# A change to a kernel

A Trainium2 kernel in Tile. Each change is traced through the code before it is run; then its result is given, and at the end why.

## The inputs

From the reference program:

~~~python
D_MODEL = 2048
BATCH = 1
SEQ = 256
DEPTH = 1
PLE_DIM = 256
D_FF = ((8 * D_MODEL // 3 + 255) // 256) * 256
MIX_WIDTH = D_MODEL
GDN_HEAD_DIM = 128
GDN_WIDTH = MIX_WIDTH // 2
GDN_HEADS = GDN_WIDTH // GDN_HEAD_DIM
SSM_HEAD_DIM = 64
SSM_WIDTH = MIX_WIDTH - GDN_WIDTH
SSM_HEADS = SSM_WIDTH // SSM_HEAD_DIM
SSM_GROUPS = 2
SSM_STATE = 128
CONV_K = 4
CHUNK = 64
EPS = 1e-6
GDN_QKV_DIM = 3 * GDN_WIDTH
SSM_XBC_DIM = SSM_WIDTH + 2 * SSM_GROUPS * SSM_STATE
IN_SIZES = (GDN_QKV_DIM, GDN_WIDTH, GDN_HEADS, GDN_HEADS, SSM_WIDTH, SSM_XBC_DIM, SSM_HEADS)
IN_DIM = sum(IN_SIZES)
IN_SPLITS = tuple(int(s) for s in np.cumsum(IN_SIZES)[:-1])
kernel_name = 'hybrid_gdn_ssd_macaron_block'
~~~

The reference program's inputs, by name, type and shape:

~~~text
x: float32 [1, 256, 2048]
p: float32 [1, 1, 256, 256]
ffn1_norm: float32 [1, 2048]
ffn1_w_gate: float32 [1, 2048, 5632]
ffn1_w_up: float32 [1, 2048, 5632]
ffn1_w_down: float32 [1, 5632, 2048]
mix_norm: float32 [1, 2048]
w_in: float32 [1, 2048, 6688]
gdn_conv_w: float32 [1, 4, 3072]
gdn_a_log: float32 [1, 8]
gdn_dt_bias: float32 [1, 8]
gdn_out_norm: float32 [1, 128]
ssm_conv_w: float32 [1, 4, 1536]
ssm_conv_b: float32 [1, 1536]
ssm_a_log: float32 [1, 16]
ssm_dt_bias: float32 [1, 16]
ssm_d: float32 [1, 16]
ssm_out_norm: float32 [1, 1024]
w_out: float32 [1, 2048, 2048]
ffn2_norm: float32 [1, 2048]
ffn2_w_gate: float32 [1, 2048, 5632]
ffn2_w_up: float32 [1, 2048, 5632]
ffn2_w_down: float32 [1, 5632, 2048]
ple_norm: float32 [1, 2048]
ple_w_gate: float32 [1, 2048, 2048]
ple_w_proj: float32 [1, 256, 2048]
ple_post_norm: float32 [1, 2048]
final_norm: float32 [2048]
~~~

## The kernel

This version passes the check below. Parts that the changes do not touch are left out, as marked.

~~~python
from contextlib import ExitStack
import numpy as np
import concourse.bass as bass
import concourse.tile as tile
from concourse import mybir
from concourse._compat import with_exitstack
F32 = mybir.dt.float32
F32R = mybir.dt.float32r
AF = mybir.ActivationFunctionType
ALU = mybir.AluOpType
PSUM = bass.MemoryType.PSUM
P = 128
PIECE = 1024
T = 256
D = 2048
KD = D // P
F = 5632
NF = F // P
HF = NF // 2
# ... lines 20 to 22 left out
EPS = 1e-6
BIG = -1e30
PARAMS = [
    ("ffn1", 16), ("mix", 16), ("ffn2", 16), ("ple", 16), ("post", 16), ("final", 16),
    ("gconv", 96), ("sconv", 48), ("sbias", 12), ("snorm", 8), ("gnorm", 1), ("sd", 8),
# ... lines 28 to 30 left out
_o = 0
for _n, _c in PARAMS:
# ... lines 33 to 47 stand in the diff
    nc = tc.nc
    act, dve, pool, pe = nc.scalar, nc.vector, nc.gpsimd, nc.tensor
    cp = ctx.enter_context(tc.tile_pool(name="cp", bufs=1))
    rawp = ctx.enter_context(tc.tile_pool(name="rawp", bufs=3))
    hip = ctx.enter_context(tc.tile_pool(name="hip", bufs=4))
# ... lines 53 to 60 stand in the diff
    part = cp.tile([P, NPAR], F32, name="part")
    cont = cp.tile([P, NCON], F32, name="cont")
    ones = cp.tile([P, P], F32, name="ones")
# ... lines 64 to 85 stand in the diff
        hi = hip.tile([P, PIECE], F32R, tag="hi", name="hi")[:, :n]
        lo = lop.tile([P, PIECE], F32R, tag="lo", name="lo")[:, :n]
        act.copy(hi, src)
        dve.tensor_tensor(out=lo, in0=src, in1=hi.bitcast(F32), op=ALU.subtract)
        return hi.rearrange("p (k m) -> p k m", m=P), lo.rearrange("p (k m) -> p k m", m=P)
    def chain(ps, hi, lo, ah, al, ks, first=True, last=True):
        for i, (w, k) in enumerate(ks):
# ... lines 93 to 109 stand in the diff
        act.activation(xh[:, k, :], hT[:, k, :], AF.Copy, scale=w)
        dve.scalar_tensor_tensor(out=xl[:, k, :], in0=hT[:, k, :], scalar=w, in1=xh[:, k, :].bitcast(F32),
                                 op0=ALU.mult, op1=ALU.subtract)
    def sumsq(acc, src, first):
        if first:
            act.activation(acc, src, AF.Square)
            return
        sq = tp.tile([P, 2, T], F32, tag="sq", name="sq", bufs=1)
        act.activation(sq, src, AF.Square)
        pool.tensor_tensor(out=acc, in0=acc, in1=sq, op=ALU.add)
    def rsq(m, n, name):
        y = small.tile([P, n], F32, tag=f"rsq{n}", name=name)
        pool.tensor_tensor(out=y, in0=m, in1=mhalf[:, :n], op=ALU.pow)
        t = small.tile([P, n], F32, tag=f"rsqt{n}", name=name + "t")
        dve.tensor_tensor(out=t, in0=y, in1=y, op=ALU.mult)
        dve.scalar_tensor_tensor(out=t, in0=t, scalar=-0.5, in1=m, op0=ALU.mult, op1=ALU.mult)
        dve.scalar_tensor_tensor(out=y, in0=t, scalar=1.5, in1=y, op0=ALU.add, op1=ALU.mult)
# ... lines 127 to 169 stand in the diff
                    act.activation(s, t, AF.Silu)
                    dve.tensor_tensor(out=s, in0=u, in1=s, op=ALU.mult)
                    act.copy(hh[:, f:f + 2, :], s)
                    dve.tensor_tensor(out=hl[:, f:f + 2, :], in0=s, in1=hh[:, f:f + 2, :].bitcast(F32),
                                      op=ALU.subtract)
                for o in range(0, KD, 2):
                    ps = mm_bank("d")
                    for j in range(2):
                        product(ps[:, j, :], [wd[half, o + j, q] for q in range(2)], hh, hl, list(range(HF)))
                    t = ft.tile([P, 2, T], F32, tag="t", name="t")
                    dve.tensor_tensor(out=t, in0=ps, in1=over(rh, 2), op=ALU.mult)
                    dve.tensor_tensor(out=hT[:, o:o + 2, :], in0=hT[:, o:o + 2, :], in1=t, op=ALU.add)
                    if half == 1:
                        split_x(o, next_name)
                        split_x(o + 1, next_name)
                        sumsq(new, hT[:, o:o + 2, :], o == 0)
        return new
    acc = new_acc()
    for k in range(KD):
# ... lines 189 to 202 stand in the diff
        dve.tensor_scalar(gcw, pv("gconv").rearrange("p (t k) -> p t k", k=4), 0.5, None, op0=ALU.mult)
        scw = mp.tile([P, 12, 4], F32, name="scw")
        dve.tensor_scalar(scw, pv("sconv").rearrange("p (t k) -> p t k", k=4), 0.5, None, op0=ALU.mult)
        scb = mp.tile([P, 12], F32, name="scb")
        dve.tensor_scalar(scb, pv("sbias"), 0.5, None, op0=ALU.mult)
        raw = load(wnar)
        ps = mm_bank("nar")
        for k in range(0, KD, 8):
# ... lines 211 to 218 left out
        sT = tp.tile([P, 2, T], F32, tag="sq", name="sT", bufs=1)[0:32, 0, :]
        dve.tensor_tensor(out=sT, in0=ps[0:32, 0, :], in1=r[0:32, :], op=ALU.mult)
        ps = mx_bank("scp")
# ... lines 222 to 225 left out
        sp = mp.tile([P, 2, 24], F32, name="sp")
# ... lines 227 to 231 left out
        act.activation(s1, s1, AF.Exp, scale=-1.0)
# ... lines 233 to 237 left out
        for n in (15, 13, 11, 9, 7, 5, 3):
            dve.scalar_tensor_tensor(out=s3, in0=s3, scalar=2.0 / n, in1=s2, op0=ALU.add, op1=ALU.mult)
        dve.scalar_tensor_tensor(out=s3, in0=s3, scalar=2.0, in1=s1, op0=ALU.add, op1=ALU.mult)
        dve.scalar_tensor_tensor(out=sp, in0=sp, scalar=0.0, in1=s3, op0=ALU.max, op1=ALU.add)
# ... lines 242 to 283 stand in the diff
                else:
                    act.activation(u[:, j, :], cin[:, j, 0:T], AF.Identity, bias=cb[:, j:j + 1],
                                   scale=cw[:, j, 0:1])
# ... lines 287 to 298 stand in the diff
            return t
# ... lines 300 to 423 stand in the diff
            dve.tensor_tensor(out=rq2, in0=rq2, in1=so, op=ALU.mult)
            dve.tensor_scalar(rq2, rq2, EPS, None, op0=ALU.add)
            ro = rsq(rq2, 4, "ro")
# ... lines 427 to 471 stand in the diff
                    pe.transpose(ps[:, (2 * c + j) * P:(2 * c + j + 1) * P], XS[:, j, c * P:(c + 1) * P], ident)
            xd = m2.tile([P, 2, 4, 64], F32, tag="xd", name="xd", bufs=1)
            for c in range(2):
                dve.tensor_tensor(out=xd[:, c], in0=ps[:, c * T:(c + 1) * T].rearrange("p (h v) -> p h v", h=4),
                                  in1=dt[:, c, h0:h0 + 4].unsqueeze(2).to_broadcast([P, 4, 64]), op=ALU.mult)
# ... lines 477 to 507 stand in the diff
            dve.tensor_tensor(out=er, in0=ps[:, 0:T].rearrange("p (j l) -> p j l", j=2), in1=er, op=ALU.mult)
            for j in range(2):
                t = 2 * i + j
# ... lines 511 to 538 stand in the diff
            ps = mm_bank("wo")
            for j in range(2):
                product(ps[:, j, :], [wout[o + j]], oh, ol, order)
            dve.tensor_tensor(out=hT[:, o:o + 2, :], in0=hT[:, o:o + 2, :], in1=ps, op=ALU.add)
# ... lines 543 to 559 stand in the diff
            for o in range(0, 8, 2):
                if o % 4 == 0:
                    hi, lo = split(raw[:, o * 2 * P:(o + 4) * 2 * P])
                ps = mm_bank("pj")
                for j in range(2):
                    chain(ps[:, j, :], hi, lo, ph, pl, [(2 * (o % 4 + j) + k, k) for k in range(2)])
# ... lines 566 to 596 stand in the diff
    return np.ascontiguousarray(a[tiles]).reshape(len(tiles), P, k)
def _down(w):
    a = w.reshape(2, 2, QF, P, KD, P).transpose(0, 4, 1, 3, 2, 5)
    return np.ascontiguousarray(a).reshape(2, KD, 2, P, QF * P)
def _up(g, u):
    both = np.stack([_columns(g, list(range(NF))), _columns(u, list(range(NF)))], axis=1)
# ... lines 603 to 605 left out
def kernel(**inputs):
# ... lines 607 to 612 left out
    gdn = []
# ... lines 614 to 651 left out
    for name, arr in arrays.items():
        arr = np.ascontiguousarray(arr)
        feeds[f"in_{name}"] = arr
        args.append(nc.dram_tensor(f"in_{name}", arr.shape, mybir.dt.from_np(arr.dtype), kind="ExternalInput").ap())
    args.append(nc.dram_tensor("out_T", (P, KD, T), F32, kind="ExternalOutput").ap())
# ... lines 657 to 661 left out
~~~

## The check

Each version is built for the chip and then run in the instruction-level simulator with its race detector on. The run must end, and the outputs must be finite and agree with the reference within bounds. A version can fail by a data race, a semaphore race, a deadlock, NaN or inf, wrong values, a read of memory that it has not written, or a refusal by the build. The simulator fills memory that was never written with NaN and refuses most reads of bytes that still belong to an earlier tile. Tile gives a tile its slot at its first write; tiles of one tag take their slots in the order in which the code first writes them, while other ready work may be reordered; a deadlock over slots is found when the kernel is built. The race detector takes semaphore waits and drains, with what follows from them, as order. Queue order serves between TensorE's matmuls and transposes, except in the row-tile case below; on another engine it does not order a compute instruction's write after an earlier compute instruction's read, whatever the distance. It also counts as data races, when nothing orders them, two engines on one PSUM bank and 32-partition quadrant, reads included; two matmuls from different row tiles of one tiling mode into one bank and quadrant; and two Pool instructions in which different Q7 cores both read or both write the same 16 partitions, the cores being counted from each operand's start partition. A wait on an engine's compute instruction covers its earlier compute instructions. Most reads of SBUF or PSUM bytes last written under another tensor's name are refused, padding included.

## Change 1, to the kernel above

~~~diff
--- before.py
+++ after.py
@@ -33,15 +33,18 @@
     POFF[_n] = (_o, _c)
     _o += _c
 NPAR = _o
-LEVELS = [1, 2, 4, 8, 16, 32, 64]
-NCON = P * (3 + len(LEVELS) + 1)
+BS = 16
+LEVELS = [16, 32, 64]
+WAIT = 6
+NCON = P * (3 + len(LEVELS))
+PER = BS * P + BS
+NSC = 4 * (P // BS) * PER
 def constant_pack():
     i = np.arange(P)
     r, c = i[:, None], i[None, :]
     parts = [r == c, r <= c, np.where(r <= c, 0.0, BIG)]
     for s in LEVELS:
         parts.append((r // (2 * s) == c // (2 * s)) & ((r // s) % 2 == 1) & ((c // s) % 2 == 0))
-    parts.append(parts[3].T)
     return np.concatenate([np.asarray(a, np.float32) for a in parts], axis=1)
 @with_exitstack
 def tile_hybrid_block(ctx, tc, xT, pT, con, par, wgu1, wd1, wnar, win, wout, wgu2, wd2, wproj, wple, outT):
@@ -53,8 +56,8 @@
     lop = ctx.enter_context(tc.tile_pool(name="lop", bufs=4))
     small = ctx.enter_context(tc.tile_pool(name="small", bufs=2))
     tp = ctx.enter_context(tc.tile_pool(name="tp", bufs=2))
-    psm = ctx.enter_context(tc.tile_pool(name="psm", bufs=5, space=PSUM))
-    psx = ctx.enter_context(tc.tile_pool(name="psx", bufs=3, space=PSUM))
+    psm = ctx.enter_context(tc.tile_pool(name="psm", bufs=4, space=PSUM))
+    psx = ctx.enter_context(tc.tile_pool(name="psx", bufs=4, space=PSUM))
     hT = cp.tile([P, KD, T], F32, name="hT")
     xh = cp.tile([P, KD, T], F32R, name="xh")
     xl = cp.tile([P, KD, T], F32R, name="xl")
@@ -64,22 +67,18 @@
     pool.memset(ones, 1.0)
     ident, upper, cmask = (cont[:, i * P:(i + 1) * P] for i in range(3))
     lmask = {s: cont[:, (3 + i) * P:(4 + i) * P] for i, s in enumerate(LEVELS)}
-    lmask_t = cont[:, (3 + len(LEVELS)) * P:(4 + len(LEVELS)) * P]
     def pv(name):
         o, c = POFF[name]
         return part[:, o:o + c]
     def over(ap, n):
-        return ap.unsqueeze(1).to_broadcast([P, n, ap.shape[-1]])
+        return ap.unsqueeze(1).to_broadcast([ap.shape[0], n, ap.shape[-1]])
     def mm_bank(name):
         return psm.tile([P, 2, T], F32, tag="mm", name=name)
     def mx_bank(name):
         return psx.tile([P, 512], F32, tag="mx", name=name)
-    def load(src, pieces=1):
-        n = src.shape[-1]
+    def load(src):
         raw = rawp.tile([P, 2048], F32, tag="raw", name="raw")
-        st = n // pieces
-        for i in range(pieces):
-            nc.sync.dma_start(raw[:, i * st:(i + 1) * st], src[:, i * st:(i + 1) * st])
+        nc.sync.dma_start(raw[:, :src.shape[-1]], src)
         return raw
     def split(src):
         n = src.shape[-1]
@@ -93,17 +92,25 @@
             pe.matmul(ps, hi[:, w, :], ah[:, k, :], start=first and i == 0, stop=False)
             pe.matmul(ps, hi[:, w, :], al[:, k, :], start=False, stop=False)
             pe.matmul(ps, lo[:, w, :], ah[:, k, :], start=False, stop=last and i == len(ks) - 1)
-    def product(ps, srcs, ah, al, ks, pieces=1):
+    def product(ps, srcs, ah, al, ks, step=PIECE // P):
         done, total = 0, len(ks)
         for src in srcs:
-            raw = load(src, pieces)
-            n = src.shape[-1] // P
-            st = PIECE // P
-            for w in range(0, n, st):
-                m = min(st, n - w)
+            raw = first.pop() if first else load(src)
+            n = total // len(srcs)
+            for w in range(0, n, step):
+                m = min(step, n - w)
                 hi, lo = split(raw[:, w * P:(w + m) * P])
                 chain(ps, hi, lo, ah, al, [(i, ks[done + i]) for i in range(m)], done == 0, done + m == total)
                 done += m
+                tick()
+    side = []
+    def tick():
+        for g in list(side):
+            if next(g, g) is g:
+                side.remove(g)
+    def drain(gens):
+        while any(g in side for g in gens):
+            tick()
     full = list(range(KD))
     def split_x(k, wname):
         w = pv(wname)[:, k:k + 1]
@@ -127,43 +134,48 @@
         return y
     mhalf = cp.tile([P, 16], F32, name="mhalf")
     pool.memset(mhalf, -0.5)
-    def token_rstd(acc, width, name):
-        ps = mx_bank(name + "ps")
-        for c in range(2):
-            for j in range(2):
-                pe.matmul(ps[:, c:c + 1], acc[:, j, c * P:(c + 1) * P], ones[:, 0:1], start=j == 0, stop=j == 1)
+    def row_rstd(squares, width, name):
         m = small.tile([P, 2], F32, tag="rm", name=name + "m")
-        dve.tensor_scalar(m, ps[:, 0:2], 1.0 / width, EPS, op0=ALU.mult, op1=ALU.add)
-        return rsq(m, 2, name)
-    def row_rstd(acc, width, name):
-        y = token_rstd(acc, width, name)
+        banks = [mx_bank(f"{name}{c}") for c in range(2)]
+        for i, sq in enumerate(squares):
+            for c, ps in enumerate(banks):
+                pe.matmul(ps[:, 0:1], sq[:, c * P:(c + 1) * P], ones[:, 0:1], start=i == 0,
+                          stop=i == len(squares) - 1)
+        for c, ps in enumerate(banks):
+            dve.tensor_scalar(m[:, c:c + 1], ps[:, 0:1], 1.0 / width, EPS, op0=ALU.mult, op1=ALU.add)
+        y = rsq(m, 2, name)
         ps = mx_bank(name + "row")
         for c in range(2):
             pe.matmul(ps[:, c * P:(c + 1) * P], y[:, c:c + 1].to_broadcast([P, P]), ident, start=True, stop=True)
         return ps[:, :T]
+    def halves(acc):
+        return [acc[:, 0, :], acc[:, 1, :]]
     def new_acc():
         return tp.tile([P, 2, T], F32, tag="acc", name="acc")
     nc.scalar.dma_start(part, par)
+    nc.scalar.dma_start(cont[:, :P], con[:, :P])
+    raw = rawp.tile([P, 2048], F32, tag="raw", name="raw")
     for k in range(0, KD, 4):
-        nc.gpsimd.dma_start(hT[:, k:k + 4, :], xT[:, k:k + 4, :])
-    nc.scalar.dma_start(cont, con)
-    def ffn(wgu, wd, wname, acc, next_name, first_pieces=1):
+        nc.sync.dma_start(hT[:, k:k + 4, :], xT[:, k:k + 4, :])
+        nc.sync.dma_start(raw[:, k * P:(k + 4) * P], wgu1[0, 0, :, k * P:(k + 4) * P])
+    first = [raw]
+    def ffn(wgu, wd, acc, next_name):
         with tc.tile_pool(name="hid", bufs=1) as hp, tc.tile_pool(name="ft", bufs=2) as ft:
             hh = hp.tile([P, HF, T], F32R, name="hh")
             hl = hp.tile([P, HF, T], F32R, name="hl")
             r = hp.tile([P, T], F32, name="r")
             rh = hp.tile([P, T], F32, name="rh")
-            row = row_rstd(acc, D, "ffn")
-            dve.tensor_copy(r, row)
-            act.mul(rh, row, 0.5)
             new = new_acc()
             for half in range(2):
                 for f in range(0, HF, 2):
                     g, u = mm_bank("g"), mm_bank("u")
                     for j in range(2):
                         for b, ps in ((0, g), (1, u)):
-                            product(ps[:, j, :], [wgu[half * HF + f + j, b]], xh, xl, full, first_pieces)
-                            first_pieces = 1
+                            product(ps[:, j, :], [wgu[half * HF + f + j, b]], xh, xl, full, 4 if first else 8)
+                    if half == 0 and f == 0:
+                        row = row_rstd(halves(acc), D, "ffn")
+                        dve.tensor_copy(r, row)
+                        act.mul(rh, row, 0.5)
                     t = ft.tile([P, 2, T], F32, tag="t", name="t")
                     s = ft.tile([P, 2, T], F32, tag="s", name="s")
                     dve.tensor_tensor(out=t, in0=g, in1=over(r, 2), op=ALU.mult)
@@ -189,14 +201,16 @@
         split_x(k, "ffn1")
         if k % 2:
             sumsq(acc, hT[:, k - 1:k + 1, :], k == 1)
-    acc = ffn(wgu1, wd1, "ffn1", acc, "mix", 4)
+    acc = ffn(wgu1, wd1, acc, "mix")
+    nc.gpsimd.dma_start(cont[:, P:], con[:, P:])
     with ExitStack() as mix:
         mp = mix.enter_context(tc.tile_pool(name="mp", bufs=1))
         m2 = mix.enter_context(tc.tile_pool(name="m2", bufs=2))
         oT = mp.tile([P, GH, T], F32, name="oT")
+        yT = mp.tile([P, 8, T], F32, name="yT")
         r = mp.tile([P, T], F32, name="r")
         rh = mp.tile([P, T], F32, name="rh")
-        row = row_rstd(acc, D, "mix")
+        row = row_rstd(halves(acc), D, "mix")
         dve.tensor_copy(r, row)
         act.mul(rh, row, 0.5)
         gcw = mp.tile([P, 24, 4], F32, name="gcw")
@@ -242,42 +256,43 @@
         dt = sp[:, :, 8:24]
         ea = mp.tile([P, 24], F32, name="ea")
         act.activation(ea, pv("alog"), AF.Exp)
-        gl = mp.tile([P, 2, 24], F32, name="gl")
-        dve.scalar_tensor_tensor(out=gl, in0=sp, scalar=-1.0, in1=over(ea, 2), op0=ALU.mult, op1=ALU.mult)
+        gl = mp.tile([P, 2, 32], F32, name="gl")
+        pool.memset(gl[:, :, 24:32], 0.0)
+        dve.scalar_tensor_tensor(out=gl[:, :, 0:24], in0=sp, scalar=-1.0, in1=over(ea, 2), op0=ALU.mult, op1=ALU.mult)
         beta = mp.tile([P, 2, GH], F32, name="beta")
         act.activation(beta, sc[:, :, 24:32], AF.Exp, scale=-1.0)
         dve.tensor_scalar(beta, beta, 1.0, None, op0=ALU.add)
         dve.reciprocal(beta, beta)
         ps = mx_bank("gcp")
-        pe.matmul(ps[:, 0:48], upper, gl.rearrange("p c n -> p (c n)"), start=True, stop=True)
-        pe.matmul(ps[:, 48:72], ones, gl[:, 0, :], start=True, stop=True)
+        pe.matmul(ps[:, 0:64], upper, gl.rearrange("p c n -> p (c n)"), start=True, stop=True)
+        pe.matmul(ps[:, 64:88], ones, gl[:, 0, 0:24], start=True, stop=True)
         gc = mp.tile([P, 2, 24], F32, name="gc")
-        dve.tensor_copy(gc, ps[:, 0:48].rearrange("p (c n) -> p c n", c=2))
+        dve.tensor_copy(gc, ps[:, 0:64].rearrange("p (c n) -> p c n", c=2)[:, :, 0:24])
+        dte = mp.tile([P, 24], F32, name="dte")
+        dve.tensor_tensor(out=dte, in0=ps[:, 64:88], in1=gc[:, 0, :], op=ALU.subtract)
+        act.activation(dte, dte, AF.Exp)
         ngc = mp.tile([P, 2, 24], F32, name="ngc")
         dve.tensor_scalar(ngc, gc, -1.0, None, op0=ALU.mult)
+        ps = mx_bank("gct")
+        pe.matmul(ps[0:64, 0:P], gl.rearrange("p c n -> p (c n)"), upper, start=True, stop=True)
+        gct = m2.tile([64, P], F32, tag="gct", name="gct", bufs=1)
+        dve.tensor_copy(gct, ps[0:64, 0:P])
+        rows = tc.dram_tile([2, 32, P], F32, name="rows")
+        nc.gpsimd.dma_start(rows.rearrange("c n i -> (c n) i"), gct)
         egc = mp.tile([P, GH], F32, name="egc")
         act.activation(egc, gc[:, 1, 0:GH], AF.Exp)
         negc = mp.tile([P, GH], F32, name="negc")
         dve.tensor_scalar(negc, egc, -1.0, None, op0=ALU.mult)
-        dte = mp.tile([P, 24], F32, name="dte")
-        dve.tensor_tensor(out=dte, in0=ps[:, 48:72], in1=gc[:, 0, :], op=ALU.subtract)
-        act.activation(dte, dte, AF.Exp)
-        cins = []
-        for i in range(2):
-            t = mp.tile([P, 2, T + 3], F32, name=f"cin{i}")
-            pool.memset(t[:, :, 0:3], 0.0)
-            cins.append(t)
-        turn = [0]
+        cin = mp.tile([P, 2, T + 3], F32, name="cin")
+        pool.memset(cin[:, :, 0:3], 0.0)
         def project(w0):
             ps = mm_bank("p")
             for j in range(2):
                 product(ps[:, j, :], [win[w0 + j]], xh, xl, full)
             return ps
         def conv_silu(ps, cw, cb, outs):
-            cin = cins[turn[0] % 2]
-            turn[0] += 1
             dve.tensor_tensor(out=cin[:, :, 3:], in0=ps, in1=over(r, 2), op=ALU.mult)
-            u = m2.tile([P, 2, T], F32, tag="u", name="u")
+            u = m2.tile([P, 2, T], F32, tag="u", name="u", bufs=1)
             for j in range(2):
                 if cb is None:
                     act.activation(u[:, j, :], cin[:, j, 0:T], AF.Copy, scale=cw[:, j, 0:1])
@@ -287,12 +302,12 @@
                 for k in range(1, 4):
                     dve.scalar_tensor_tensor(out=u[:, j, :], in0=cin[:, j, k:k + T], scalar=cw[:, j, k:k + 1],
                                              in1=u[:, j, :], op0=ALU.mult, op1=ALU.add)
-            th = m2.tile([P, 2, T], F32, tag="th", name="th")
+            th = m2.tile([P, 2, T], F32, tag="th", name="th", bufs=1)
             act.activation(th, u, AF.Tanh)
             dve.scalar_tensor_tensor(out=outs, in0=th, scalar=1.0, in1=u, op0=ALU.add, op1=ALU.mult)
         def silu_gate(ps):
-            t = m2.tile([P, 2, T], F32, tag="u", name="zt")
-            th = m2.tile([P, 2, T], F32, tag="th", name="zth")
+            t = m2.tile([P, 2, T], F32, tag="u", name="zt", bufs=1)
+            th = m2.tile([P, 2, T], F32, tag="th", name="zth", bufs=1)
             dve.tensor_tensor(out=t, in0=ps, in1=over(rh, 2), op=ALU.mult)
             act.activation(th, t, AF.Tanh)
             dve.scalar_tensor_tensor(out=t, in0=th, scalar=1.0, in1=t, op0=ALU.add, op1=ALU.mult)
@@ -300,124 +315,154 @@
         def split_o(k, src, n):
             act.copy(oh[:, k:k + n, :], src)
             dve.tensor_tensor(out=ol[:, k:k + n, :], in0=src, in1=oh[:, k:k + n, :].bitcast(F32), op=ALU.subtract)
-        def decay(cols, c, name):
-            ps = mx_bank(name)
-            n = len(cols)
-            for m, (cc, col) in enumerate(cols):
-                pe.matmul(ps[:, m * P:(m + 1) * P], gl[:, cc, col:col + 1].to_broadcast([P, P]), upper,
-                          start=True, stop=True)
-            d = m2.tile([P, n, P], F32, tag="dec", name=name + "d")
-            dve.tensor_tensor(out=d, in0=ps.rearrange("p (n i) -> p n i", i=P), in1=over(cmask, n), op=ALU.add)
-            for m, (cc, col) in enumerate(cols):
-                act.activation(d[:, m, :], d[:, m, :], AF.Exp, bias=ngc[:, cc, col:col + 1])
+        def decay(src, c, name):
+            d = m2.tile([P, 4, P], F32, tag="dec", name=name)
+            nc.gpsimd.dma_start(d.rearrange("p (c n) i -> p c n i", c=src.shape[0]),
+                                src.unsqueeze(0).to_broadcast([P, *src.shape]))
+            pool.tensor_tensor(out=d, in0=d, in1=over(cmask, 4), op=ALU.add)
+            for m in range(4):
+                act.activation(d[:, m, :], d[:, m, :], AF.Exp, bias=c[m])
             return d
+        blocks = [[tc.dram_tile([NSC], F32, name=f"blk{n}{i}") for n in "lxy"] for i in range(2)]
+        def whole(t):
+            return t.rearrange("(m x) -> m x", x=NSC // 4)[:, 0:P * P].rearrange("m (p f) -> p m f", f=P)
+        def diagonal(t):
+            return t.rearrange("(b x) -> b x", x=PER)[:, :BS * P].rearrange("b (i s) -> b i s", s=P)[:, :, 0:BS]
+        zero = m2.tile([P, 4, P], F32, tag="dec", name="zero")
+        pool.memset(zero, 0.0)
+        for bl in blocks:
+            for t in bl[1:]:
+                nc.gpsimd.dma_start(whole(t), zero)
+        NB = 4 * (P // BS)
         def gdn_pair(i, KQ, V):
             h0 = 2 * i
             mats = [(c, hh) for c in range(2) for hh in range(2)]
             tok = [slice(c * P, (c + 1) * P) for c in range(2)]
-            ps = mx_bank("ss")
-            for kq in range(2):
-                sq = m2.tile([P, 2, T], F32, tag="th", name="ksq")
-                act.activation(sq, KQ[:, :, kq, :], AF.Square)
-                for m, (c, hh) in enumerate(mats):
-                    pe.matmul(ps[:, kq * 4 + m:kq * 4 + m + 1], sq[:, hh, tok[c]], ones[:, 0:1],
-                              start=True, stop=True)
+            d = decay(rows[:, h0:h0 + 2, :], [ngc[:, c, h0 + hh:h0 + hh + 1] for c, hh in mats], "gd")
+            sq = tp.tile([P, 2, T], F32, tag="sq", name="ksq", bufs=1)
+            act.activation(sq, KQ[:, :, 1, :], AF.Square)
+            yield
             ss = g2.tile([P, 8], F32, tag="ss", name="ss")
-            dve.tensor_scalar(ss, ps[:, 0:8], EPS, None, op0=ALU.add)
-            rs = rsq(ss, 8, "rs")
-            irk = g2.tile([P, 4], F32, tag="irk", name="irk")
-            dve.tensor_tensor(out=irk, in0=ss[:, 0:4], in1=rs[:, 0:4], op=ALU.mult)
-            rq = g2.tile([P, 4], F32, tag="rq", name="rq")
-            dve.tensor_scalar(rq, rs[:, 4:8], float(P) ** -0.5, None, op0=ALU.mult)
-            c1 = g2.tile([P, 4], F32, tag="c1", name="c1")
-            dve.tensor_tensor(out=c1, in0=rs[:, 0:4], in1=rs[:, 0:4], op=ALU.mult)
-            dve.tensor_tensor(out=c1.rearrange("p (c h) -> p c h", c=2), in0=c1.rearrange("p (c h) -> p c h", c=2),
-                              in1=beta[:, :, h0:h0 + 2], op=ALU.mult)
-            kdw = g2.tile([P, 2], F32, tag="kdw", name="kdw")
-            dve.tensor_tensor(out=kdw, in0=c1[:, 0:2], in1=dte[:, h0:h0 + 2], op=ALU.mult)
-            d = decay([(c, h0 + hh) for c, hh in mats], None, "gd")
-            LA = g2.tile([P, 4, 2, P], F32, tag="LA", name="LA")
+            kk = []
             for c in range(2):
                 ps = mx_bank("kk")
                 for hh in range(2):
                     pe.matmul(ps[:, hh * T:(hh + 1) * T], KQ[:, hh, 0, tok[c]], KQ[:, hh, :, tok[c]],
                               start=True, stop=True)
+                kk.append(ps)
                 for hh in range(2):
                     m = 2 * c + hh
-                    dve.scalar_tensor_tensor(
-                        out=LA[:, m, :, :], in0=ps[:, hh * T:(hh + 1) * T].rearrange("p (a i) -> p a i", a=2),
-                        scalar=c1[:, m:m + 1], in1=over(d[:, m, :], 2), op0=ALU.mult, op1=ALU.mult)
-            X = g2.tile([P, 4, P], F32, tag="X", name="X")
-            Y = g2.tile([P, 4, P], F32, tag="Y", name="Y")
-            Q = g2.tile([P, 4, P], F32, tag="Q", name="Q")
-            def four(lhs, rhs, name):
-                ps = mx_bank(name)
-                for m in range(4):
-                    pe.matmul(ps[:, m * P:(m + 1) * P], lhs[:, m, :], rhs[:, m, :], start=True, stop=True)
-                return ps.rearrange("p (m i) -> p m i", i=P)
+                    junk = g2.tile([P, P], F32, tag="junk", name="junk")
+                    dve.scalar_tensor_tensor(out=junk, in0=ps[:, hh * T:hh * T + P], scalar=1.0, in1=ident,
+                                             op0=ALU.mult, op1=ALU.mult, accum_out=ss[:, m:m + 1])
+            ps = mx_bank("ss")
+            for m, (c, hh) in enumerate(mats):
+                pe.matmul(ps[:, m:m + 1], sq[:, hh, tok[c]], ones[:, 0:1], start=True, stop=True)
+            dve.tensor_copy(ss[:, 4:8], ps[:, 0:4])
+            dve.tensor_scalar(ss, ss, EPS, None, op0=ALU.add)
+            rs = rsq(ss, 8, "rs")
+            c1 = g2.tile([P, 4], F32, tag="c1", name="c1")
+            dve.tensor_tensor(out=c1, in0=rs[:, 0:4], in1=rs[:, 0:4], op=ALU.mult)
+            dve.tensor_tensor(out=c1.rearrange("p (c h) -> p c h", c=2), in0=c1.rearrange("p (c h) -> p c h", c=2),
+                              in1=beta[:, :, h0:h0 + 2], op=ALU.mult)
+            LA = g2.tile([P, 4, 2, P], F32, tag="LA", name="LA")
+            for m, (c, hh) in enumerate(mats):
+                dve.scalar_tensor_tensor(
+                    out=LA[:, m, :, :], in0=kk[c][:, hh * T:(hh + 1) * T].rearrange("p (a i) -> p a i", a=2),
+                    scalar=c1[:, m:m + 1], in1=over(d[:, m, :], 2), op0=ALU.mult, op1=ALU.mult)
             LT = LA[:, :, 0, :]
-            dve.tensor_tensor(out=Y, in0=LT, in1=over(lmask_t, 4), op=ALU.mult)
-            dve.tensor_tensor(out=Y, in0=over(ident, 4), in1=Y, op=ALU.subtract)
-            ps = four(LT, over(ident, 4), "i1")
-            dve.tensor_tensor(out=Q, in0=ps, in1=over(lmask[1], 4), op=ALU.mult)
-            dve.tensor_tensor(out=X, in0=over(ident, 4), in1=Q, op=ALU.subtract)
-            for s in LEVELS[1:]:
-                ps = four(LT, X, f"ip{s}")
-                dve.tensor_tensor(out=Q, in0=ps, in1=over(lmask[s], 4), op=ALU.mult)
-                if s != LEVELS[-1]:
-                    ps = four(Y, Q, f"ix{s}")
-                    dve.tensor_tensor(out=X, in0=X, in1=ps, op=ALU.subtract)
-                ps = four(Q, Y, f"iy{s}")
-                dve.tensor_tensor(out=Y, in0=Y, in1=ps, op=ALU.subtract)
+            irk = g2.tile([P, 4], F32, tag="irk", name="irk")
+            dve.tensor_tensor(out=irk, in0=ss[:, 0:4], in1=rs[:, 0:4], op=ALU.mult)
+            rq = g2.tile([P, 4], F32, tag="rq", name="rq")
+            dve.tensor_scalar(rq, rs[:, 4:8], float(P) ** -0.5, None, op0=ALU.mult)
+            kdw = g2.tile([P, 2], F32, tag="kdw", name="kdw")
+            dve.tensor_tensor(out=kdw, in0=c1[:, 0:2], in1=dte[:, h0:h0 + 2], op=ALU.mult)
+            yield
+            bl, bx, by = blocks[i % 2]
+            nc.gpsimd.dma_start(whole(bl), LT)
+            Lb = g2.tile([NB, BS, BS], F32, tag="Lb", name="Lb", bufs=1)
+            Xb = g2.tile([NB, BS, BS], F32, tag="Xb", name="Xb", bufs=1)
+            Yb = g2.tile([NB, BS, BS], F32, tag="Yb", name="Yb", bufs=1)
+            tb = g2.tile([NB, BS * BS // 4], F32, tag="tb", name="tb", bufs=1)
+            nc.gpsimd.dma_start(Lb, diagonal(bl))
+            pool.memset(Xb, 0.0)
+            pool.memset(Xb.rearrange("p i c -> p (i c)")[:, 0:BS * BS:BS + 1], 1.0)
+            for j in range(BS - 1):
+                n = BS - 1 - j
+                t = tb[:, :n * (j + 1)].rearrange("p (n c) -> p n c", c=j + 1)
+                dve.tensor_tensor(out=t, in0=Lb[:, j, j + 1:].unsqueeze(2).to_broadcast([NB, n, j + 1]),
+                                  in1=over(Xb[:, j, 0:j + 1], n), op=ALU.mult)
+                dve.tensor_tensor(out=Xb[:, j + 1:, 0:j + 1], in0=Xb[:, j + 1:, 0:j + 1], in1=t, op=ALU.subtract)
+            dve.tensor_copy(Yb, Xb.rearrange("p i c -> p c i"))
+            nc.gpsimd.dma_start(diagonal(bx), Xb)
+            nc.gpsimd.dma_start(diagonal(by), Yb)
+            X = g2.tile([P, 4, P], F32, tag="X", name="X", bufs=1)
+            Y = g2.tile([P, 4, P], F32, tag="Y", name="Y", bufs=1)
+            nc.gpsimd.dma_start(X, whole(bx))
+            nc.gpsimd.dma_start(Y, whole(by))
             ps = mx_bank("vt")
             for m, (c, hh) in enumerate(mats):
                 pe.transpose(ps[:, m * P:(m + 1) * P], V[:, hh, tok[c]], ident)
             xv = g2.tile([P, 4, P], F32, tag="xv", name="xv")
             for m in range(4):
                 act.mul(xv[:, m, :], ps[:, m * P:(m + 1) * P], irk[:, m:m + 1])
+            yield
             ps = mx_bank("kt")
             for hh in range(2):
                 pe.transpose(ps[:, hh * P:(hh + 1) * P], KQ[:, hh, 0, tok[0]], ident)
-            kd = g2.tile([P, 2, P], F32, tag="kd", name="kd", bufs=1)
+            kd = g2.tile([P, 2, P], F32, tag="kd", name="kd")
             for hh in range(2):
                 act.mul(kd[:, hh, :], ps[:, hh * P:(hh + 1) * P], kdw[:, hh:hh + 1])
-            y = xv
+            for _ in range(WAIT):
+                yield
+            def four(lhs, rhs, name):
+                ps = mx_bank(name)
+                for m in range(4):
+                    pe.matmul(ps[:, m * P:(m + 1) * P], lhs[:, m, :], rhs[:, m, :], start=True, stop=True)
+                return ps.rearrange("p (m i) -> p m i", i=P)
+            Q = g2.tile([P, 4, P], F32, tag="Q", name="Q")
+            for s in LEVELS:
+                ps = four(LT, X, f"ip{s}")
+                dve.tensor_tensor(out=Q, in0=ps, in1=over(lmask[s], 4), op=ALU.mult)
+                yield
+                px = four(Y, Q, f"ix{s}") if s != LEVELS[-1] else None
+                ps = four(Q, Y, f"iy{s}")
+                if px is not None:
+                    dve.tensor_tensor(out=X, in0=X, in1=px, op=ALU.subtract)
+                dve.tensor_tensor(out=Y, in0=Y, in1=ps, op=ALU.subtract)
+                yield
+            def two(lhs, rhs, name):
+                ps = mx_bank(name)
+                for hh in range(2):
+                    pe.matmul(ps[:, hh * P:(hh + 1) * P], lhs[hh], rhs[:, hh, :], start=True, stop=True)
+                return ps[:, 0:T].rearrange("p (h v) -> p h v", h=2)
             S = g2.tile([P, 2, P], F32, tag="S", name="S", bufs=1)
+            qs = g2.tile([P, 2, P], F32, tag="qs", name="qs", bufs=1)
             o = g2.tile([P, 4, P], F32, tag="Q", name="o")
-            for c in range(2):
-                if c == 1:
-                    ps = mx_bank("st")
-                    for hh in range(2):
-                        pe.matmul(ps[:, hh * P:(hh + 1) * P], kd[:, hh, :], y[:, hh, :], start=True, stop=True)
-                    dve.tensor_copy(S, ps[:, 0:T].rearrange("p (h v) -> p h v", h=2))
-                    pk = mx_bank("ks")
-                    for hh in range(2):
-                        for kq in range(2):
-                            pe.matmul(pk[:, (2 * kq + hh) * P:(2 * kq + hh + 1) * P], KQ[:, hh, kq, tok[1]],
-                                      S[:, hh, :], start=True, stop=True)
-                    qs = g2.tile([P, 2, P], F32, tag="qs", name="qs", bufs=1)
-                    for hh in range(2):
-                        dve.scalar_tensor_tensor(out=xv[:, 2 + hh, :], in0=pk[:, hh * P:(hh + 1) * P],
-                                                 scalar=negc[:, h0 + hh:h0 + hh + 1], in1=xv[:, 2 + hh, :],
-                                                 op0=ALU.mult, op1=ALU.add)
-                        act.mul(qs[:, hh, :], pk[:, (2 + hh) * P:(3 + hh) * P], egc[:, h0 + hh:h0 + hh + 1])
-                ps = mx_bank("y")
-                for hh in range(2):
-                    pe.matmul(ps[:, hh * P:(hh + 1) * P], Y[:, 2 * c + hh, :], xv[:, 2 * c + hh, :],
-                              start=True, stop=True)
-                dve.tensor_copy(y[:, 2 * c:2 * c + 2, :], ps[:, 0:T].rearrange("p (h v) -> p h v", h=2))
-                ps = mx_bank("o")
-                for hh in range(2):
-                    pe.matmul(ps[:, hh * P:(hh + 1) * P], LA[:, 2 * c + hh, 1, :], y[:, 2 * c + hh, :],
-                              start=True, stop=True)
-                pv_ = ps[:, 0:T].rearrange("p (h v) -> p h v", h=2)
-                if c == 0:
-                    dve.tensor_copy(o[:, 0:2, :], pv_)
-                else:
-                    dve.tensor_tensor(out=o[:, 2:4, :], in0=pv_, in1=qs, op=ALU.add)
+            y0, y1 = xv[:, 0:2, :], xv[:, 2:4, :]
+            ps = two([Y[:, hh, :] for hh in range(2)], y0, "y0")
+            dve.tensor_copy(y0, ps)
+            yield
+            ps = two([kd[:, hh, :] for hh in range(2)], y0, "st")
+            dve.tensor_copy(S, ps)
+            ps = two([LA[:, hh, 1, :] for hh in range(2)], y0, "o0")
+            act.copy(o[:, 0:2, :], ps)
+            yield
+            pk = two([KQ[:, hh, 0, tok[1]] for hh in range(2)], S, "ks")
+            pq = two([KQ[:, hh, 1, tok[1]] for hh in range(2)], S, "qs")
+            for hh in range(2):
+                dve.scalar_tensor_tensor(out=y1[:, hh, :], in0=pk[:, hh, :], scalar=negc[:, h0 + hh:h0 + hh + 1],
+                                         in1=y1[:, hh, :], op0=ALU.mult, op1=ALU.add)
+                act.mul(qs[:, hh, :], pq[:, hh, :], egc[:, h0 + hh:h0 + hh + 1])
+            yield
+            ps = two([Y[:, 2 + hh, :] for hh in range(2)], y1, "y1")
+            dve.tensor_copy(y1, ps)
+            yield
+            ps = two([LA[:, 2 + hh, 1, :] for hh in range(2)], y1, "o1")
+            dve.tensor_tensor(out=o[:, 2:4, :], in0=ps, in1=qs, op=ALU.add)
             so = g2.tile([P, 4], F32, tag="so", name="so")
-            junk = g2.tile([P, P], F32, tag="junk", name="junk")
             for m in range(4):
+                junk = g2.tile([P, P], F32, tag="junk", name="junk")
                 act.activation(junk, o[:, m, :], AF.Square, accum_out=so[:, m:m + 1])
             rq2 = g2.tile([P, 4], F32, tag="rq2", name="rq2")
             dve.scalar_tensor_tensor(out=rq2, in0=rq, scalar=1.0 / P, in1=rq, op0=ALU.mult, op1=ALU.mult)
@@ -427,45 +472,54 @@
             dve.tensor_tensor(out=ro, in0=ro, in1=rq, op=ALU.mult)
             for m in range(4):
                 act.mul(o[:, m, :], o[:, m, :], ro[:, m:m + 1])
+            yield
+            yield
             ps = mx_bank("ot")
             for m, (c, hh) in enumerate(mats):
                 pe.transpose(ps[:, hh * T + c * P:hh * T + (c + 1) * P], o[:, m, :], ident)
             act.copy(oT[:, h0:h0 + 2, :], ps.rearrange("p (h t) -> p h t", h=2))
         gdn_pool = ExitStack()
         g2 = gdn_pool.enter_context(tc.tile_pool(name="g2", bufs=2))
+        gdn = []
         for i in range(4):
-            KQ = g2.tile([P, 2, 2, T], F32, tag="KQ", name="KQ")
+            KQ = g2.tile([P, 2, 2, T], F32, tag="KQ", name="KQ", bufs=3)
             V = g2.tile([P, 2, T], F32, tag="V", name="V", bufs=1)
             for which in range(3):
-                ps = project(6 * i + 2 * which)
-                dst = V if which == 2 else KQ[:, :, which, :]
                 j = 6 * i + 2 * which
-                conv_silu(ps, gcw[:, j:j + 2, :], None, dst)
-            gdn_pair(i, KQ, V)
-        gdn_pool.close()
-        op = mix.enter_context(tc.tile_pool(name="op", bufs=1))
-        oh = op.tile([P, 16, T], F32R, name="oh")
-        ol = op.tile([P, 16, T], F32R, name="ol")
-        yT = op.tile([P, 8, T], F32, name="yT")
+                conv_silu(project(j), gcw[:, j:j + 2, :], None, V if which == 2 else KQ[:, :, which, :])
+            gdn.append(gdn_pair(i, KQ, V))
+            side.append(gdn[-1])
         BC = mp.tile([P, 2, 2, T], F32, name="BC")
         for which in range(2):
             ps = project(24 + 2 * which)
             conv_silu(ps, scw[:, 2 * which:2 * which + 2, :], scb[:, 2 * which:2 * which + 2], BC[:, which, :, :])
-        ps = mx_bank("cb")
-        for c in range(2):
+        CB = mp.tile([P, 4, P], F32, name="CB")
+        Bt = mp.tile([P, 2, P], F32, name="Bt")
+        def ssd_start():
+            yield
+            ps = mx_bank("cb")
+            for c in range(2):
+                for g in range(2):
+                    pe.matmul(ps[:, (2 * c + g) * P:(2 * c + g + 1) * P], BC[:, 0, g, c * P:(c + 1) * P],
+                              BC[:, 1, g, c * P:(c + 1) * P], start=True, stop=True)
+            dve.tensor_copy(CB, ps.rearrange("p (n i) -> p n i", i=P))
+            ps = mx_bank("bt")
             for g in range(2):
-                pe.matmul(ps[:, (2 * c + g) * P:(2 * c + g + 1) * P], BC[:, 0, g, c * P:(c + 1) * P],
-                          BC[:, 1, g, c * P:(c + 1) * P], start=True, stop=True)
-        CB = mp.tile([P, 4, P], F32, name="CB")
-        dve.tensor_copy(CB, ps.rearrange("p (n i) -> p n i", i=P))
-        ps = mx_bank("bt")
-        for g in range(2):
-            pe.transpose(ps[:, g * P:(g + 1) * P], BC[:, 0, g, 0:P], ident)
-        Bt = mp.tile([P, 2, P], F32, name="Bt")
-        act.copy(Bt, ps[:, 0:T].rearrange("p (g n) -> p g n", g=2))
+                pe.transpose(ps[:, g * P:(g + 1) * P], BC[:, 0, g, 0:P], ident)
+            act.copy(Bt, ps[:, 0:T].rearrange("p (g n) -> p g n", g=2))
+        side.append(ssd_start())
         def ssd_quad(i, XS):
             g = i // 2
             h0 = 4 * i
+            ds = [decay(rows[c:c + 1, 8 + h0:12 + h0, :], [ngc[:, c, 8 + h0 + n:9 + h0 + n] for n in range(4)], "sd")
+                  for c in range(2)]
+            er = m2.tile([P, 2, P], F32, tag="er", name="er", bufs=1)
+            for hh in range(2):
+                nc.gpsimd.dma_start(er[64 * hh:64 * hh + 64],
+                                    rows[1, 8 + h0:12 + h0, :].rearrange("(j h) l -> h j l", h=2)[hh:hh + 1]
+                                    .to_broadcast([64, 2, P]))
+            act.activation(er, er, AF.Exp)
+            yield
             ps = mx_bank("xt")
             for c in range(2):
                 for j in range(2):
@@ -477,31 +531,20 @@
             xe = m2.tile([P, 4, 64], F32, tag="xe", name="xe", bufs=1)
             dve.tensor_tensor(out=xe, in0=xd[:, 0],
                               in1=dte[:, 8 + h0:12 + h0].unsqueeze(2).to_broadcast([P, 4, 64]), op=ALU.mult)
-            Ws = []
             for c in range(2):
-                d = decay([(c, 8 + h0 + n) for n in range(4)], c, "sd")
-                W = m2.tile([P, 4, P], F32, tag="W", name="W")
-                dve.tensor_tensor(out=W, in0=d, in1=over(CB[:, 2 * c + g, :], 4), op=ALU.mult)
-                Ws.append(W)
+                dve.tensor_tensor(out=ds[c], in0=ds[c], in1=over(CB[:, 2 * c + g, :], 4), op=ALU.mult)
+            yield
+            ps = mx_bank("ss0")
+            pe.matmul(ps[:, 0:T], Bt[:, g, :], xe.rearrange("p h v -> p (h v)"), start=True, stop=True)
+            St = m2.tile([P, 2, P], F32, tag="St", name="St", bufs=1)
+            act.copy(St, ps[:, 0:T].rearrange("p (j v) -> p j v", j=2))
+            yield
             py = mx_bank("py")
             for j in range(2):
                 for hh in range(2):
                     for c in range(2):
                         pe.matmul(py[hh * 64:(hh + 1) * 64, j * T + c * P:j * T + (c + 1) * P],
-                                  xd[:, c, 2 * j + hh, :], Ws[c][:, 2 * j + hh, :], start=True, stop=True)
-            ps = mx_bank("ss0")
-            pe.matmul(ps[:, 0:T], Bt[:, g, :], xe.rearrange("p h v -> p (h v)"), start=True, stop=True)
-            St = m2.tile([P, 2, P], F32, tag="St", name="St", bufs=1)
-            act.copy(St, ps[:, 0:T].rearrange("p (j v) -> p j v", j=2))
-            glx = m2.tile([P, 4, 64], F32, tag="glx", name="glx", bufs=1)
-            pool.tensor_copy(glx, gl[:, 1, 8 + h0:12 + h0].unsqueeze(2).to_broadcast([P, 4, 64]))
-            ps = mx_bank("er")
-            for j in range(2):
-                pe.matmul(ps[:, j * P:(j + 1) * P],
-                          glx[:, 2 * j:2 * j + 2, :].rearrange("p h v -> p (h v)"), upper,
-                          start=True, stop=True)
-            er = m2.tile([P, 2, P], F32, tag="er", name="er", bufs=1)
-            act.activation(er, ps[:, 0:T].rearrange("p (j l) -> p j l", j=2), AF.Exp)
+                                  xd[:, c, 2 * j + hh, :], ds[c][:, 2 * j + hh, :], start=True, stop=True)
             ps = mx_bank("yo")
             for j in range(2):
                 pe.matmul(ps[:, j * P:(j + 1) * P], St[:, j, :], BC[:, 1, g, P:T], start=True, stop=True)
@@ -511,28 +554,41 @@
                 dve.scalar_tensor_tensor(out=yT[:, t, :], in0=XS[:, j, :], scalar=pv("sd")[:, t:t + 1],
                                          in1=py[:, j * T:(j + 1) * T], op0=ALU.mult, op1=ALU.add)
             dve.tensor_tensor(out=yT[:, 2 * i:2 * i + 2, P:T], in0=yT[:, 2 * i:2 * i + 2, P:T], in1=er, op=ALU.add)
+        ssd = []
         for i in range(4):
             XS = m2.tile([P, 2, T], F32, tag="XS", name="XS")
-            ps = project(28 + 2 * i)
-            conv_silu(ps, scw[:, 4 + 2 * i:6 + 2 * i, :], scb[:, 4 + 2 * i:6 + 2 * i], XS)
-            ssd_quad(i, XS)
-        for g in range(2):
-            sacc = new_acc()
-            for i in (2 * g, 2 * g + 1):
-                z = silu_gate(project(36 + 2 * i))
-                dve.tensor_tensor(out=yT[:, 2 * i:2 * i + 2, :], in0=yT[:, 2 * i:2 * i + 2, :], in1=z, op=ALU.mult)
-                sumsq(sacc, yT[:, 2 * i:2 * i + 2, :], i == 2 * g)
-            row = row_rstd(sacc, 512, "sn")
+            conv_silu(project(28 + 2 * i), scw[:, 4 + 2 * i:6 + 2 * i, :], scb[:, 4 + 2 * i:6 + 2 * i], XS)
+            ssd.append(ssd_quad(i, XS))
+            side.append(ssd[-1])
+        def group_norm(g, sacc):
+            yield
+            row = row_rstd(halves(sacc), 512, "sn")
             for t in range(4 * g, 4 * g + 4):
                 dve.scalar_tensor_tensor(out=yT[:, t, :], in0=yT[:, t, :], scalar=pv("snorm")[:, t:t + 1],
                                          in1=row, op0=ALU.mult, op1=ALU.mult)
             for t in range(4 * g, 4 * g + 4, 2):
                 split_o(8 + t, yT[:, t:t + 2, :], 2)
+        op = None
+        for g in range(2):
+            sacc = new_acc()
+            for i in (2 * g, 2 * g + 1):
+                z = silu_gate(project(36 + 2 * i))
+                drain([ssd[i]])
+                dve.tensor_tensor(out=yT[:, 2 * i:2 * i + 2, :], in0=yT[:, 2 * i:2 * i + 2, :], in1=z, op=ALU.mult)
+                sumsq(sacc, yT[:, 2 * i:2 * i + 2, :], i == 2 * g)
+            if op is None:
+                drain(gdn)
+                gdn_pool.close()
+                op = mix.enter_context(tc.tile_pool(name="op", bufs=1))
+                oh = op.tile([P, 16, T], F32R, name="oh")
+                ol = op.tile([P, 16, T], F32R, name="ol")
+            side.append(group_norm(g, sacc))
         for i in range(4):
             z = silu_gate(project(44 + 2 * i))
             dve.scalar_tensor_tensor(out=z, in0=oT[:, 2 * i:2 * i + 2, :], scalar=pv("gnorm"), in1=z,
                                      op0=ALU.mult, op1=ALU.mult)
             split_o(2 * i, z, 2)
+        drain(list(side))
         acc = new_acc()
         order = list(range(8, 16)) + list(range(8))
         for o in range(0, KD, 2):
@@ -543,17 +599,15 @@
             split_x(o, "ffn2")
             split_x(o + 1, "ffn2")
             sumsq(acc, hT[:, o:o + 2, :], o == 0)
-    acc = ffn(wgu2, wd2, "ffn2", acc, "ple")
-    with ExitStack() as fin:
-        fp = fin.enter_context(tc.tile_pool(name="fp", bufs=1))
-        f2 = fin.enter_context(tc.tile_pool(name="f2", bufs=2))
-        praw = fp.tile([P, 2, T], F32, name="praw")
-        nc.gpsimd.dma_start(praw, pT)
-        ph = fp.tile([P, 2, T], F32R, name="ph")
-        pl = fp.tile([P, 2, T], F32R, name="pl")
-        act.copy(ph, praw)
-        dve.tensor_tensor(out=pl, in0=praw, in1=ph.bitcast(F32), op=ALU.subtract)
-        pp = fp.tile([P, KD, T], F32, name="pp")
+    fp = ctx.enter_context(tc.tile_pool(name="fp", bufs=1))
+    praw = fp.tile([P, 2, T], F32, name="praw")
+    nc.gpsimd.dma_start(praw, pT)
+    ph = fp.tile([P, 2, T], F32R, name="ph")
+    pl = fp.tile([P, 2, T], F32R, name="pl")
+    act.copy(ph, praw)
+    dve.tensor_tensor(out=pl, in0=praw, in1=ph.bitcast(F32), op=ALU.subtract)
+    pp = fp.tile([P, KD, T], F32, name="pp")
+    def embed():
         pacc = new_acc()
         for b in range(2):
             raw = load(wproj[b])
@@ -566,31 +620,45 @@
                 t = 8 * b + o
                 act.copy(pp[:, t:t + 2, :], ps)
                 sumsq(pacc, pp[:, t:t + 2, :], t == 0)
+        return pacc
+    pacc = embed()
+    acc = ffn(wgu2, wd2, acc, "ple")
+    rp = fp.tile([P, T], F32, name="rp")
+    act.mul(rp, row_rstd(halves(pacc), D, "post"), 0.5)
+    for k in range(KD):
+        dve.scalar_tensor_tensor(out=pp[:, k, :], in0=pp[:, k, :], scalar=pv("post")[:, k:k + 1], in1=rp,
+                                 op0=ALU.mult, op1=ALU.mult)
+    with tc.tile_pool(name="f2", bufs=2) as f2:
         rh = fp.tile([P, T], F32, name="rh")
-        act.mul(rh, row_rstd(acc, D, "ple"), 0.5)
-        rp = fp.tile([P, T], F32, name="rp")
-        act.mul(rp, row_rstd(pacc, D, "post"), 0.5)
-        for k in range(KD):
-            dve.scalar_tensor_tensor(out=pp[:, k, :], in0=pp[:, k, :], scalar=pv("post")[:, k:k + 1], in1=rp,
-                                     op0=ALU.mult, op1=ALU.mult)
-        acc = new_acc()
+        new = new_acc()
+        squares = halves(new)
         for o in range(0, KD, 2):
-            ps = mm_bank("pg")
+            last = o == KD - 2
+            pair = [mm_bank("pg") for _ in range(2)] if last else [mm_bank("pg")] * 2
             for j in range(2):
-                product(ps[:, j, :], [wple[o + j]], xh, xl, full)
-            t = f2.tile([P, 2, T], F32, tag="t", name="t")
-            dve.tensor_tensor(out=t, in0=ps, in1=over(rh, 2), op=ALU.mult)
-            act.activation(t, t, AF.Tanh)
-            dve.scalar_tensor_tensor(out=t, in0=t, scalar=1.0, in1=pp[:, o:o + 2, :], op0=ALU.add, op1=ALU.mult)
-            h = hT[:, o:o + 2, :]
-            dve.tensor_tensor(out=h, in0=h, in1=t, op=ALU.add)
-            sumsq(acc, h, o == 0)
-            for k in (o, o + 1):
-                act.mul(pp[:, k, :], hT[:, k, :], pv("final")[:, k:k + 1])
-        row = row_rstd(acc, D, "final")
-        for k in range(0, KD, 4):
-            dve.tensor_tensor(out=pp[:, k:k + 4, :], in0=pp[:, k:k + 4, :], in1=over(row, 4), op=ALU.mult)
-            nc.sync.dma_start(outT[:, k:k + 4, :], pp[:, k:k + 4, :])
+                product(pair[j][:, j, :], [wple[o + j]], xh, xl, full)
+            if o == 0:
+                act.mul(rh, row_rstd(halves(acc), D, "ple"), 0.5)
+            for j, n in ((0, 1), (1, 1)) if last else ((0, 2),):
+                t = f2.tile([P, 2, T], F32, tag="t", name="t")[:, :n, :]
+                dve.tensor_tensor(out=t, in0=pair[j][:, j:j + n, :], in1=over(rh, n), op=ALU.mult)
+                act.activation(t, t, AF.Tanh)
+                dve.scalar_tensor_tensor(out=t, in0=t, scalar=1.0, in1=pp[:, o + j:o + j + n, :],
+                                         op0=ALU.add, op1=ALU.mult)
+                h = hT[:, o + j:o + j + n, :]
+                dve.tensor_tensor(out=h, in0=h, in1=t, op=ALU.add)
+                if last:
+                    sq = f2.tile([P, T], F32, tag="sql", name="sql")
+                    act.activation(sq, h[:, 0, :], AF.Square)
+                    squares.append(sq)
+                else:
+                    sumsq(new, h, o == 0)
+                for k in range(o + j, o + j + n):
+                    act.mul(pp[:, k, :], hT[:, k, :], pv("final")[:, k:k + 1])
+        row = row_rstd(squares, D, "final")
+        for k, n in ((0, 2), (2, 2), (4, 4), (8, 4), (12, 4)):
+            dve.tensor_tensor(out=pp[:, k:k + n, :], in0=pp[:, k:k + n, :], in1=over(row, n), op=ALU.mult)
+            nc.sync.dma_start(outT[:, k:k + n, :], pp[:, k:k + n, :])
 def _columns(w, tiles):
     k, m = w.shape
     a = w.reshape(k // P, P, m // P, P).transpose(2, 1, 0, 3)
~~~

### Trace

1. The diff in order.
 - Constants: LEVELS becomes 16, 32, 64; NCON = 128*6 = 768; PER = 16*128+16 = 2064; NSC = 4*8*2064 = 66048; `lmask_t` goes.
 - Pools: psm 5→4 and psx 3→4 banks, 8 in all.
 - `over` takes the partition count from its operand; `load` loses its pieces; `product` takes `first.pop()` and calls `tick()`.
 - Mixer: `gl` padded to 32 columns, `gct` and DRAM `rows`, one `cin`, `decay` by broadcast DMA, DRAM `blocks`, `gdn_pair` as a generator with a 16-block inverse.
 - SSD as generators, `group_norm`, late `op` pool, `drain` calls.
 - Tail: `embed` before ffn2, last pair split over two banks.

2. Constants. `constant_pack` yields 3+3 parts, 768 columns, matching NCON. The first DMA writes `cont[:, :P]`, the second `cont[:, P:]`. `upper`, `cmask` and `lmask` are first read in the mixer, after the second DMA is traced. No column is read unwritten.

3. First weights. `first = [raw]` is filled in four 512-column pieces covering 0..2047 of `wgu1[0, 0]`, the first source that `product` asks for. The step argument `4 if first else 8` is evaluated before the pop, so 4; afterwards 8. `chain` has its own parameter `first`, while `product` reads the closure list and has no local of that name. In `product`, `n = total // len(srcs)`: up 16; down 22/2 = 11; wproj uses `chain`.

4. `row_rstd`: is a bank shared by open groups? Chunk 0 and chunk 1 accumulate in different banks, interleaved over the squares; the Trainium skill's PSUM page says a second start in one bank and quadrant would clear the first group's bits, and two banks avoid that. Banks needed: 2, then the row bank, of 4. The final call has 3 squares; `sq` has shape [P, T], sliced per chunk. In the final part `new` accumulates pairs o=0..12, and the last pair adds one square for each of its tiles: `squares` is halves(new) plus two, four in all. `sql` has bufs 2, so both live. The count of three above is corrected to four.

5. ffn order: g and u take 2 banks, `row` is read after the products of f=0, through mx banks. `r` and `rh` are written before `t` reads `r`, in program order. psm has 4 banks: g,u twice. Down takes one. For the last tail pair two `pg` banks are used, with only `[:, 0]` written in one and `[:, 1]` in the other; the reads `pair[j][:, j:j+n]` match the written halves.

6. `gl`: [P,2,32] has columns 24:32 zeroed by Pool and 0:24 written by VectorE. The matmul takes 64 columns; `ps[:, 64:88]` is another group in the same bank, with start=True on both; each is one complete matmul, so clearing bits loses nothing. `gc` reads columns 0:24 of each 32. `gct` = gl^T upper, [64,128]: row c*32+n is the cumulative sum, the value the old decay matmul gave. `rows` is [2,32,P], written whole by the DMA from `gct`. Later DMAs read `rows`; Tile tracks a DRAM tile as it tracks others. `tc.dram_tile` is a builder call whose existence no printed line disproves.

7. `decay` for gdn: src `rows[:, h0:h0+2, :]` is [2,2,128], destination `p (c n) i -> p c n i` with c=2, n=2. m = 2c+hh, matching `mats`. Bias is ngc of the same column. For SSD, src is [1,4,128], c=1, n=4. The source repeats by step 0, which the DMA page permits. The mask add on Pool touches SBUF only; `over(cmask, 4)` is an in-place op with two SBUF inputs, all starting at partition 0, so core k works on its own 16 partitions.

8. "dec" slots: bufs 2 (m2). Writers in code order: `zero`, then gd0... and two `sd` per quad. `zero` is released after 4 DMAs. Each `decay` runs at a generator's first step. gd of pair i lives until LA is made, one yield later. `ds` of quad i lives until `py`, three yields later. Could two quads overlap? The next XS projection does 2 products × 2 pieces = 4 ticks. Side generators are each stepped once per tick. Quad i, appended after its projection: tick 1 decay, 2 xt/ds, 3 ss0, 4 py and finish. Quad i+1 is appended after those 4 ticks, so its allocation follows the last read of ds(i). A fifth `next` would end it, yet the body's last part runs in tick 4 and ends there.
 Are gdn pairs still holding "dec" then? LA is made on the second tick, so no.

9. gdn pair overlap. A pair's projections give 12 ticks. Yields: decay; LA; inverse/xv; kd; 6 waits; 3 levels × 2; y0; o0; ks; y1; rest; extra; ot. About 23 ticks, so two pairs run together. Tags with bufs 1: V, written by pair i+1's third `conv_silu`, which precedes pair i+1's start; pair i read V at its third tick, inside the next 12. Closed. Lb/Xb/Yb/tb: used in tick 3 only. X and Y bufs 1: X(i) is written at tick 3, Y(i) is last read at "y1". Counting segments: 1 decay, 2 LA, 3 inverse, 4 kd; the six yields after it split, so segments 5..9 are empty and segment 10 holds level 16 part one; 11 level 16 part two, 12, 13, 14, and 15 the last part two; 16 two(y0); 17 st/o0; 18 ks; 19 y1; 20 o1 to the ro scale; 21 empty; 22 ot.
 Let me restate it against the next pair's tick 3 = tick 15 of this pair: does Y(i+1) ask for its slot before Y(i)'s last read at 19?

10. The slot is asked at pair i+1's segment 3 in code order, at tick 15, by the DMA `nc.gpsimd.dma_start(Y, whole(by))`. Y(i) still has accesses to come in code traced later: at 16 and 19. `side` order puts pair i first in each tick, so its segment 15 is traced first. The release of Y(i) depends on all its accessors, including those traced later. So the new Y waits for pair i's y1 matmul. Does that matmul wait on anything behind the waiting DMA? The DMA sits on the Pool queue; pair i's segments 16 to 20 use `two`, VectorE, ScalarE, and Pool only in `rsq` (segment 20, `pool.tensor_tensor` pow), which comes after y1. X(i)'s last read is segment 14, traced already. The y1 chain needs mx banks: "y0","st","o0","ks","qs","y1". Pair i+1's segment 3 takes "vt" after, read by `act.mul` with irk, which needs no Y. So "vt" drains. kd "kt" drains likewise. Pair i+1's level-16 bank is first written at its tick 10, long after in code. The wait is a delay, not a cycle: every instruction that releases Y(i) is independent of Y(i+1).

11. Tags with bufs 2: Q and o share "Q". Pair i writes Q at 10, o at 17; pair i+1 writes Q at its 10 = tick 22 of pair i, o(i) being last read at 22 by "ot". First-write order: Q_i, o_i, Q_{i+1}: Q_i is finished at 15. S and qs bufs 1: used 17 to 20, the next at 29. LA bufs 2: LA(i) to 20; LA(i+2) at 26. KQ bufs 3: KQ(i+3) is written after pair i's end. xv, kd, small tags bufs 2: distance 24. rsq tags in `small`: `rs` read until segment 2 as rs, then rq; two slots suffice. `kk` holds 2 mx banks plus "ss" = 3 of 4; `px` plus "iy" 2.

12. Inverse arithmetic. `whole(bl)` lays m at stride NSC/4 = 16512 = 8*2064, with partition p at p*128. `diagonal` takes block b at stride 2064, row i at +128, 16 columns: block b=8m+k starts at m*16512 + k*(2048+16), that is row 16k, column 16k. The last block's slice to 2048: 31*2064+2048 = 66032 ≤ 66048. Off-diagonals of bx, by are zeroed once from `zero`, and each pair rewrites only diagonals, so they stay zero.
 Lb[b, j, i] holds LT[j,i] = L[i,j]; X row updates `X[i,c] -= L[i,j] X[j,c]` give the inverse by columns j=0..14. `tb` size: n*(j+1) max at j=7: 8*8 = 64 = 256/4. Yb = transpose, as Y was X^T. Levels 16..64 match the old recursion with `lmask`. LT's diagonal (i=j) is never read in Lb, since the slice starts at j+1. Does Lb's strict part below the diagonal matter? It is exp of BIG, zero.
 `junk` with ident gives the diagonal k·k as ss. Sound.

13. DRAM tiles: `diagonal(bx)` written, `whole(bx)` read: a strided view under `(b x)` against `(m x)`; both are rearranges of one tile, so overlap is tracked. `bl` untouched gaps: whole 16384 of 16512, diagonal end within it (14448+16*... 7*2064+15*128+16 = 16384). All reads are written. The zero DMAs come before the diagonal writes on the same tile.

14. Pools: `gdn_pool.close()` then `op`, with `yT` moved to `mp`; m2 was opened before g2, so stack order holds. mp growth: yT 8 KiB moved, CB/Bt/BC as before. Is there room? Persistent: hT, xh, xl 48 KiB; cont 3; rawp 24; hip 16; lop 16; tp acc 4 + sq 2 (some tags bufs 1). About 114 KiB with part. mp: oT 8, yT 8, r/rh 2, cin 2, BC 4, CB 2, Bt 1, small 2, about 30. m2: gct .5, u 2, th 2, dec 4, xd/xe 2, St/er 2, XS 4, about 17. g2: KQ 12, V 2, LA 8, Lb/Xb/Yb/tb 3.25, X/Y 4, xv 4, kd 2, Q 4, S/qs 2, junk 1, about 43. Sum near 204 of about 208 KiB, within the margin that calls for bytes; `lop` bufs 4 and the `part` width (317 columns, about 1.2 KiB) are counted. BC, CB, Bt and `ident` slots are in mp. Added up: 16*3+3+1.2+.5+.1 = 52.8; 24+16+16 = 56; tp 6; small under 0.5; gives 115.3. mp: 8+8+2+2.02+1.1 conv weights+4+2+1+about 2 = 30.1. m2 16.5; g2 42.6. Total 204.5 KiB, under the limit. ffn2 with fp: 115.3 + fp (2+2+2+16+2 = 24) + hid 46 + ft 8 = 193.

15. `embed` runs with `pacc` held during ffn2; acc has bufs 2. Live: the mixer's `acc` (from wout), `pacc`, then `new` in ffn2. `new`'s first write is at the down stage, after `row_rstd(acc)` was traced at f=0, so the mixer's slot frees. `pacc` is read before the final `new`. In the mixer, sacc for g=0, g=1, then `acc`: sacc 0 is read at the second step of `group_norm`, in ticks; `drain(list(side))` precedes acc. Closed.

16. Forecast: the riskiest access is Y's single slot at tick 15, closed because y1's inputs never sit behind the waiting Pool DMA. What also bears on it is Pool order: `sumsq` and `rsq` of pair i come later. No fault is established; a tight space total and slot order leave some doubt.

Verdict before the run: it passes the check (chance of passing: 66 in 100).

### Result

The version passed the check.

## Why change 1 passed

A near version read memory that it had not written, or went out of bounds:

~~~text
RuntimeError: Attempt to read data for psum tensor gct_8509 (id: 70) accessed memory that's partially uninitialized
~~~

From that version to this one:

~~~diff
--- before.py
+++ after.py
@@ -269,4 +269,7 @@
         gc = mp.tile([P, 2, 24], F32, name="gc")
         dve.tensor_copy(gc, ps[:, 0:64].rearrange("p (c n) -> p c n", c=2)[:, :, 0:24])
+        dte = mp.tile([P, 24], F32, name="dte")
+        dve.tensor_tensor(out=dte, in0=ps[:, 64:88], in1=gc[:, 0, :], op=ALU.subtract)
+        act.activation(dte, dte, AF.Exp)
         ngc = mp.tile([P, 2, 24], F32, name="ngc")
         dve.tensor_scalar(ngc, gc, -1.0, None, op0=ALU.mult)
@@ -281,7 +284,4 @@
         negc = mp.tile([P, GH], F32, name="negc")
         dve.tensor_scalar(negc, egc, -1.0, None, op0=ALU.mult)
-        dte = mp.tile([P, 24], F32, name="dte")
-        dve.tensor_tensor(out=dte, in0=ps[:, 64:88], in1=gc[:, 0, :], op=ALU.subtract)
-        act.activation(dte, dte, AF.Exp)
         cin = mp.tile([P, 2, T + 3], F32, name="cin")
         pool.memset(cin[:, :, 0:3], 0.0)
~~~

Hunk 7 uses one Python name, `ps`, for two PSUM banks in turn. `ps = mx_bank("gcp")` receives the column sums: `pe.matmul(ps[:, 64:88], ones, gl[:, 0, 0:24], start=True, stop=True)`. Shortly after, `ps = mx_bank("gct")` rebinds the name, and `pe.matmul(ps[0:64, 0:P], ...)` writes only partitions 0 to 63 of that bank.

The risk is `dte`, which reads `ps[:, 64:88]` on all 128 partitions. In the passing version `dve.tensor_tensor(out=dte, in0=ps[:, 64:88], in1=gc[:, 0, :], op=ALU.subtract)` stands before the rebinding, so it reads gcp, which the `ones` matmul filled on all 128 partitions.

The near version kept that line after `negc`, where `ps` means gct. Columns 64 to 87 lie inside the written 0 to 127, but partitions 64 to 127 were never written, so the read is partly uninitialized. The message names `gct` and says "partially uninitialized", which fits exactly. The rule, a read of memory not written is refused, comes from the check and the message. Partitions 0 to 63 would have held cumulative sums rather than totals, so the values would be wrong there too (not run).

The slot and DRAM layouts that the change adds held as well: the run passed.

On a chip. No chip run of this version is shown, and a pass in the simulator leaves that open.

The trace in hindsight. The forecast was right, but no step tested which bank `dte` reads; step 6 covered `gl`, gcp and gct and passed over it. The pass was reached without closing the place where the near version broke.

False: step 3, "Each agrees with QF = 11": the up product takes 16 blocks, and only the down product takes 11. False: step 4, "The final call has 3 squares": four, as the step itself corrects. Step 8, "A fifth `next` would end it": three yields, so the fourth ends it. Step 14, "xd/xe 2": 2 + 1 = 3 KiB, so m2 is about 17.5, not "16.5". Also in step 14, "1.1 conv weights": `gcw`, `scw` and `scb` take 384 + 192 + 48 = 624 bytes, about 0.6 KiB, so the total is about 205 KiB; and `ident` is a slice of `cont` in `cp`, not a slot in `mp`. Step 16, "`sumsq` and `rsq` of pair i": `gdn_pair` calls no `sumsq`.

The result settles the space and slot doubts of steps 10 and 14 and the `tc.dram_tile` doubt of step 6. Step 14 rested partly on left-out lines.

To carry over. When a change inserts a block that rebinds a reused name such as `ps` to a new bank, check for each later read through that name which bank it now means, and whether all its partitions were written.
